# A change to a kernel

A Trainium2 kernel in raw Bass. Each change is traced through the code before it is run; then its result is given, and at the end why.

## The inputs

From the reference program:

~~~python
D_MODEL = 1024
BATCH = 1
SEQ = 128
DEPTH = 4
DEC_BATCH = 1
DEC_SEQ = 256
PAST_LEN = 128
GRID_W = 64
N_MIXERS = 3
N_GMLP_LAYERS = (DEPTH + 2) // 3
N_SSD_LAYERS = (DEPTH + 1) // 3
N_HGRN_LAYERS = DEPTH // 3
ALPHA = (2.0 * DEPTH) ** 0.25
BETA = (8.0 * DEPTH) ** -0.25
LN_EPS = 1e-5
GMLP_CHUNK = 128
GMLP_WIDTH = 2 * D_MODEL
GMLP_GROUPS = 8
GMLP_GROUP_DIM = GMLP_WIDTH // GMLP_GROUPS
SSD_INNER = 2 * D_MODEL
SSD_HEADDIM = 64
SSD_HEADS = SSD_INNER // SSD_HEADDIM
SSD_GROUPS = 4
SSD_STATE = 128
SSD_CONV = 3
SSD_CHUNK = 128
SSD_CONV_DIM = SSD_INNER + 2 * SSD_GROUPS * SSD_STATE
SSD_IN_DIM = SSD_INNER + SSD_CONV_DIM + 2 * SSD_HEADS
HGRN_HEADS = 8
HGRN_KDIM = 128
HGRN_VDIM = D_MODEL // HGRN_HEADS
HGRN_KW = HGRN_HEADS * HGRN_KDIM
HGRN_VW = HGRN_HEADS * HGRN_VDIM
HGRN_CHUNK = 64
HGRN_IN_DIM = 3 * HGRN_KW + 2 * HGRN_VW
N_EXPERTS = 16
N_EXPERT_GROUPS = 4
EXPERTS_PER_GROUP = N_EXPERTS // N_EXPERT_GROUPS
TOP_K = 2
D_EXPERT = 256
~~~

The reference program's inputs, by name, type and shape:

~~~text
x_prompt: float32 [1, 128, 1024]
x_sample: float32 [1, 256, 1024]
state_ssd: float32 [1, 1, 2, 32, 64, 128]
state_hgrn: float32 [1, 1, 2, 8, 128, 128]
c: float32 [1, 1024]
c_ctx: float32 [1024]
w_mod: float32 [4, 1024, 6144]
b_mod: float32 [4, 6144]
ln_g: float32 [4, 2, 1024]
ln_b: float32 [4, 2, 1024]
gmlp_w_in: float32 [2, 1024, 4096]
gmlp_ln_g: float32 [2, 2048]
gmlp_ln_b: float32 [2, 2048]
gmlp_w_s: float32 [2, 8, 128, 128]
gmlp_b_s: float32 [2, 8, 128]
gmlp_w_out: float32 [2, 2048, 1024]
ssd_w_in: float32 [1, 1024, 5184]
ssd_conv_w: float32 [1, 3, 3072]
ssd_conv_b: float32 [1, 3072]
ssd_dt_bias: float32 [1, 2, 32]
ssd_a_log: float32 [1, 2, 32]
ssd_d_skip: float32 [1, 32]
ssd_norm_g: float32 [1, 2048]
ssd_w_out: float32 [1, 2048, 1024]
hgrn_w_in: float32 [1, 1024, 5120]
hgrn_lb_logits: float32 [4, 2, 1024]
hgrn_norm_g: float32 [1, 128]
hgrn_w_out: float32 [1, 1024, 1024]
moe_w_router: float32 [1024, 16]
moe_b_router: float32 [16]
moe_w_gu: float32 [4, 16, 1024, 512]
moe_w_down: float32 [4, 16, 256, 1024]
~~~

## The kernel

This version passes the check below. Parts that the changes do not touch are left out, as marked.

~~~python
import math
from contextlib import ExitStack
import concourse.bass as bass
import numpy as np
from concourse import mybir
F32 = mybir.dt.float32
F32R = mybir.dt.float32r
U32 = mybir.dt.uint32
I32 = mybir.dt.int32
BF16 = mybir.dt.bfloat16
ALU = mybir.AluOpType
ACT = mybir.ActivationFunctionType
AX = mybir.AxisListType
P = 128
D = 1024
KD = D // P
LC, LS = 128, 256
T = LC + LS
NT = T // P
DEPTH = 4
ALPHA = (2.0 * DEPTH) ** 0.25
EPS = 1e-5
SEGS = ((0, 0, LC), (1, LC, T))
GW = 2 * D
NE, NG, EG = 16, 4, 4
DE = 256
SH, SP_, SG_, SN = 32, 64, 4, 128
SI = SH * SP_
SSD_IN = 2 * SI + 2 * SG_ * SN + 2 * SH
HH = 8
LEVELS = 7
BIG = 1e30
SUB = 1024
RAW = 4
RING = 8
SPL = 4
MODC = 6 * D // 256
MOD_GROUP = MODC // 6
START_MODS = 2 * MOD_GROUP
V_MODS = (0,) + (2,) * 6 + (0,)
PE_GROUPS = (1,)
# ... lines 42 to 47 stand in the diff
COL, _at = {}, 0
for _n, _w in COLS:
    COL[_n] = _at
    _at += _w
NCOL = _at
def moe_mods(l):
    n = MODC - 2 * MOD_GROUP
    return {j * STEPS // n: j for j in range(n)} if l + 1 < DEPTH else {}
def moe_order(l):
    mods, order = moe_mods(l), []
    for s in range(STEPS):
        order += [("A", s), ("B", s)] + ([("M", mods[s])] if s in mods else []) + ([("D", s - 1)] if s else [])
    return order + [("D", STEPS - 1)]
def stream_plan():
    places, rows, wide = {}, [], []
    def part(name, n, k=KD, w=False):
        for _ in range(n):
            places.setdefault(name, []).append(len(rows))
            rows.append(k)
            wide.append(w)
    for _ in range(MOD_GROUP):
        part(("mod", 0), 1, 0)
        part("mod by PE", 1, -2)
    places["mod", 0] += places["mod by PE"]
    for l in range(DEPTH):
        kind = ("gmlp", "ssd", "hgrn")[l % 3]
        outs, k = 8, 16
        if kind == "gmlp":
            for c in range(8):
                part(("mod", 0), 0 if l else V_MODS[c], 0)
                part((l, "v"), 1)
            part((l, "u"), 8)
        elif kind == "ssd":
            part((l, "dt"), 1); part((l, "xs"), 12); part((l, "z"), 8)
        else:
            part((l, "q"), 4)
            for c in range(8):
                part(("mod", l), 1 if c < MOD_GROUP else 0, 0)
                part((l, "f"), 1)
            part((l, "i"), 4); part((l, "g"), 4)
            outs, k = 4, KD
        for c in range(outs):
            for owner, _ in out_mods(l, c, outs):
                part(("mod", owner), 1, 0)
            part((l, "out"), 1, k)
        for what, _ in moe_order(l):
            part(("mod", l + 1) if what == "M" else (l, what), 1, 0 if what == "M" else -1, True)
    return places, rows, ring_slots(wide)
def ring_slots(wide):
    slots, fills, before, held, count, narrow, i = [], [], [], {}, [0] * RING, 0, 0
    for c, w in enumerate(wide):
        i = i + 1 if w and c and wide[c - 1] else 0
        s = i % RING if w else narrow % RAW
        if w and s < RAW:
            s = (narrow + s) % RAW
        if not w:
            narrow += 1
        slots.append(s)
        count[s] += 1
        fills.append(count[s])
        before.append(held.get(s) if s < RAW or i >= RING else None)
        held[s] = c
    return slots, fills, before
def out_mods(l, c, outs):
    todo = ([(l, MODC - MOD_GROUP + j) for j in range(MOD_GROUP)] if l % 3 < 2 else []) + \
           ([(l + 1, j) for j in range(MOD_GROUP)] if l + 1 < DEPTH else [])
    return todo[c * len(todo) // outs:(c + 1) * len(todo) // outs]
class Chain:
    def __init__(self, eng, sem):
        self.eng, self.sem, self.n = eng, sem, 0
    def link(self, ins):
        self.n += 1
        ins.then_inc(self.sem, 1)
        self.eng.wait_ge(self.sem, self.n)
def trunk(nc, A, O):
# ... lines 123 to 133 left out
    used = {c: n + 1 for n, c in enumerate(whole_at)}
    ctx = ExitStack()
    with ctx:
# ... lines 137 to 162 left out
        ones = fixed("ones", [P, P])
# ... lines 164 to 175 left out
        gbase = fixed("gbase", [P, NG])
        gover = fixed("gover", [P, NG])
        pcol = fixed("pcol", [P, NW])
# ... lines 179 to 201 left out
        thi = at("thi", [P, NT, D], F32R, hoff)
        tlo = at("tlo", [P, NT, D], F32R, hoff + 4 * KD * T)
        iota = ar("iota", [P, NW * P], F32, 36)
        ohi = ar("ohi", [P, NW, D], F32R, 0)
        olo = ar("olo", [P, NW, D], F32R, 24)
        spread = ar("spread", [P, NT, NW * P], F32R, 24)
        xg = ar("xg", [P, NW, KD, P], F32, 48)
        back = ar("back", [P, NW, T], F32R, 48)
        rt = ar("rt", [P, 16, NT, NE], F32, 72)
        rs = ar("rs", [P, 10, NT, NG], F32, 75)
        gone = ar("gone", [P, NT, NG], BF16, 75.5)
        gidx = ar("gidx", [P, 2], I32, 75.5625)
        slot = ar("slot", [P, NT], F32, 75.59375)
        cw8 = ar("cw8", [P, NT, 2 * EG], F32R, 75.625)
        cws = ar("cws", [P, NW, EG], F32, 75.75)
# ... lines 217 to 220 left out
        dslot = yr("dslot", [P, NT, P], F32, 7.5)
# ... lines 222 to 273 left out
        ps = ctx.enter_context(nc.psum_tensor("ps", [P, 8, 512], F32))
        def bank(b):
            return ps[:, b, 0:T]
        raw_in = [sem(f"raw_in{i}") for i in range(RING)]
        hst_out = [sem(f"hst_out{d}") for d in range(2)]
        names = """cols_in x_in consts_set hi_ready lo_ready sub_done w_sub wq_ready mac_step pe_mod_used mod_row mod_summed mod_read cond_ready
# ... lines 280 to 282 left out
            group_ready rank_done slot_ready spread_ready gid_ready cw_ready cws_done cws_ready dslot_ready srow_done srow_ready
            gather_done xg_ready moe_used sg_ready hid_ready hidt_done hidt_ready ohi_ready olo_ready back_ready moe_done
# ... lines 285 to 291 left out
        S = {n: sem(n) for n in names}
# ... lines 293 to 296 left out
        def _(sp):
# ... lines 298 to 337 left out
            for l in range(DEPTH):
# ... lines 339 to 391 left out
                for what, j in moe_order(l):
# ... lines 393 to 395 left out
                    w, e = divmod(j, EG)
                    if w >= NG and not first:
                        sp.wait_ge(S["gid_ready"], l + 1)
                        for i in range(NW - NG):
                            first[NG + i] = sp.value_load(gidx[0:1, i:i + 1], min_val=0, max_val=NE - EG)
                    one = slice(w * EG + e, w * EG + e + 1) if w < NG else bass.ds(first[w] + e, 1)
# ... lines 402 to 408 left out
        def sb(name, j=0):
            part = places[name]
            return 2 * part[j // 2] + j % 2 if j < 2 * len(part) else 2 * part[-1] + 2 + j - 2 * len(part)
# ... lines 412 to 421 left out
        def act_ssd(act, l, feed):
            for j in range(24):
# ... lines 424 to 440 left out
                act.activation(stg[:, j % 2, 1:LC + 1], ps[:, j % 4, 0:LC], ACT.Copy)
                act.activation(stg[:, j % 2, LC + 3:T + 3], ps[:, j % 4, LC:T], ACT.Copy).then_inc(S["stage_ready"], 1)
# ... lines 443 to 448 left out
            for n in range(15):
# ... lines 450 to 452 left out
                act.activation(dst, ps[:, 4 + n % 4, :], ACT.Copy).then_inc(S["xpose_read"], 1)
            for g in range(SG_):
                act.wait_ge(S["cb_done"], g + 1)
                act.activation(cb[:, :, :].rearrange("p t n -> p (t n)"), bank(6 + g % 2), ACT.Copy).then_inc(S["cb_read"], 1)
                for d in range(2):
                    act.wait_ge(S["st_done"], 4 * g + d + 1)
                    act.activation(sce[0][:, d, :, :].rearrange("p a b -> p (a b)"), ps[:, 4 + d, :], ACT.Copy).then_inc(S["stout_read"], 1)
# ... lines 460 to 480 left out
            for j in range(17):
                if j % 2 == 0 and j < 8:
                    feed(sb((l, "z"), SCAN_Z + j // 2) + 3)
                if j % 2 == 0 and 2 <= j < 10:
# ... lines 485 to 488 left out
                    act.activation(szt[:, f % 2, :], bank(f % 4), ACT.Silu).then_inc(S["z_act"], 1)
                if j:
# ... lines 491 to 495 left out
                    act.activation(syh[:, j - 1, :], sgy[:, (j - 1) % 2, :], ACT.Copy).then_inc(S["syh_ready"], 1)
            feed(sb((l, "out")) + 3)
            act.wait_ge(S["rms_done"], 16)
            act.activation(srr[:, :], bank(6), ACT.Sqrt, bias=eps[:, 0:1], scale=0.5).then_inc(S["rms_std"], 1)
# ... lines 500 to 518 left out
        def pe_ssd(pe, l, claim, release, full, by_token, out_tiles, product):
# ... lines 520 to 532 left out
            for j in range(24):
# ... lines 534 to 540 left out
                full(s, bank(j % 4), hh, hl)
                if j == 1:
# ... lines 543 to 551 left out
                    pe.matmul(ps[:, 5, 0:NT * 64], ones[:, :], dta[:, :, :].rearrange("p t h -> p (t h)"), start=True,
# ... lines 553 to 577 left out
            def z_half(f, part):
                s = sb((l, "z"), f)
                if part == 0:
                    pe.wait_ge(S["lo_ready"], nth[s] + 1)
                    claim(4 + f % 2, "gz_ready", f - f % 2 + 2)
                for k in range(4 * part, 4 * part + 4):
                    w = slice(k * P, (k + 1) * P)
                    ins = product(bank(4 + f % 2), whi[:, nth[s] % SPL, w], wlo[:, nth[s] % SPL, w], hh[:, k, :], hl[:, k, :],
                                  k == 0, k == KD - 1)
                if part:
                    ins.then_inc(S["sub_done"], 1)
            for g in range(SG_):
# ... lines 590 to 595 left out
                for j, (t, d) in enumerate(STATES):
# ... lines 597 to 631 left out
            def squares(j):
                pe.wait_ge(S["gsq_ready"], j + 1)
                pe.matmul(bank(6), mean_d[:, :], ssq[:, j % 2, :], start=(j == 0),
                          stop=(j == 15)).then_inc(S["rms_done"], 1)
            claim(6, "rms_std", 1)
            for j in range(16):
                if j % 2 == 0 and j < 8:
# ... lines 639 to 642 left out
                    full(s, bank(f % 4), hh, hl)
# ... lines 644 to 648 left out
        def dve_ssd(dve, l, link, start_residual, residual, out_chunk_mods, mod_take):
# ... lines 650 to 705 left out
            for g in range(SG_):
                if g:
                    y_out(6 * g - 1)
                for j, (t, d) in enumerate(STATES):
# ... lines 710 to 761 left out
            for m in range(KD):
                out_chunk_mods(l, m, 1)
                dve.wait_ge(S["sub_done"], nth[sb((l, "out"), 2 * m + 1)] + 1)
                link(dve.tensor_tensor(sout[:, m % 2, :], bank(m % 4), srr[:, :], ALU.mult))
# ... lines 766 to 768 left out
        def act_hgrn(act, l, feed):
# ... lines 770 to 772 left out
            for j in range(8):
# ... lines 774 to 776 left out
                act.activation(hq[:, j, :], bank(j % 4), ACT.Copy).then_inc(S["q_evac"], 1)
            for j in range(16):
# ... lines 779 to 781 left out
                act.activation(hk[:, j // 8, j % 8, :], bank(j % 4), ACT.Sigmoid).then_inc(S["f_act"], 1)
            for c in range(4):
# ... lines 784 to 786 left out
                for t in range(NT):
                    ins = act.activation(hv[:, t, c * 256:(c + 1) * 256], ps[:, 3 * (c % 2) + t, 0:256], ACT.Copy)
# ... lines 789 to 793 left out
            def head_over(h):
                act.wait_ge(S["o_done"], h + 1)
                act.activation(hq[:, h, :], bank(2), ACT.Copy)
                act.activation(hk[:, 1, h, :], bank(2), ACT.Square).then_inc(S["o_read"], 1)
# ... lines 798 to 812 left out
            def state_out(h, j):
# ... lines 814 to 816 left out
                act.activation(hsto[j][:, :], ps[:, 6 + j, 0:P], ACT.Copy).then_inc(S["stout_read"], 1)
# ... lines 818 to 823 left out
            for h in range(HH):
                more = h + 1 < HH
                for j in range(LEVELS):
# ... lines 827 to 831 left out
                    if j == 0:
                        if h:
                            act.wait_ge(S["sub_done"], nth[sb((l, "g"), h - 1)] + 1)
                            act.activation(hf[:, 0, h - 1, :], bank(GATE_BANK), ACT.Copy).then_inc(S["g_evac"], 1)
# ... lines 836 to 853 left out
            act.activation(hf[:, 0, HH - 1, :], bank(GATE_BANK), ACT.Silu).then_inc(S["hg_act"], 1)
            for d in range(2):
                act.wait_ge(hst_out[d], 16 * HH)
            for j in range(HH):
                act.wait_ge(S["hon_ready"], j + 1)
                act.activation(hoh[:, j, :], hon[:, j % 2, :], ACT.Copy).then_inc(S["hoh_ready"], 1)
# ... lines 860 to 916 left out
        def pe_hgrn(pe, l, claim, release, full, by_token, out_tiles, mod_sum, product):
            for part, n, name in (("q", 8, "q_evac"), ("f", 16, "f_act")):
                for j in range(n):
                    s = sb((l, part), j)
                    pe.wait_ge(S["lo_ready"], nth[s] + 1)
                    claim(j % 4, name, j + 1)
                    full(s, bank(j % 4), hh, hl, arrives=("hl_ready", 8 * l) if part == "q" and j == 0 else None)
                    if part == "f" and j == 2 * MOD_GROUP:
# ... lines 925 to 938 left out
            def gate_step(h, k):
# ... lines 940 to 945 left out
                ins = product(bank(GATE_BANK), whi[:, nth[s] % SPL, w], wlo[:, nth[s] % SPL, w], hh[:, k, :], hl[:, k, :], k == 0, k == KD - 1)
                if k == KD - 1:
                    ins.then_inc(S["sub_done"], 1)
            def square_sums(h):
                pe.wait_ge(S["o_read"], h + 1)
                for t in range(NT):
                    c = SUM_COL + t * HH + h
                    ins = pe.matmul(ps[:, 2, c:c + 1], hk[:, 1, h, toks(t)], ones[:, 0:1], start=True, stop=True)
# ... lines 954 to 1025 left out
        def dve_hgrn(dve, l, link, start_residual, residual, out_chunk_mods, mod_take, mod_chunk):
# ... lines 1027 to 1096 left out
            def pick(g):
# ... lines 1098 to 1100 left out
                src = bank(g % 2).rearrange("p (t n) -> p t n", t=NT)
# ... lines 1102 to 1134 left out
            for j in range(HH):
# ... lines 1136 to 1139 left out
                dve.scalar_tensor_tensor(out=hon[:, j % 2, :], in0=hq[:, j, :], scalar=c_("hng", 0), in1=bank(j % 4), op0=ALU.mult,
# ... lines 1141 to 1143 left out
            for m in range(KD):
                out_chunk_mods(l, m, 2)
                dve.wait_ge(S["sub_done"], nth[sb((l, "out"), m)] + 1)
                residual(l, m, bank(m % 4), 16)
# ... lines 1148 to 1173 left out
        @block.scalar
        def _(act):
            chain = Chain(act, S["act_step"])
            fed = [0]
            def high(n):
                s0 = order_of[n]
                split_waits(act, n)
                act.activation(split_sub(whi, s0), raw_sub(s0), ACT.Copy).then_inc(S["hi_ready"], 1)
            def feed(upto):
                first = min(upto - SPL + 1, NSUB)
                while fed[0] <= min(nth[first] + SPL - 1, nth[NSUB] - 1) and order_of[fed[0]] // 2 < first // 2 + RAW:
                    high(fed[0])
                    fed[0] += 1
            def layer_norm(q, last=False):
                for j in range(4):
                    act.wait_ge(S["diff_ready"], 4 * q + j + 1)
                    act.activation(sq[:, 2 * j:2 * j + 2, :], y[:, 2 * j:2 * j + 2, :], ACT.Square).then_inc(S["sq_ready"], 1)
                act.wait_ge(S["var_done"], q + 1)
                act.activation(std[:, :], bank(5), ACT.Sqrt, bias=eps[:, 0:1]).then_inc(S["std_ready"], 1)
                l, w = q // 2, q % 2
                for k in range(KD):
                    act.wait_ge(S["norm_ready"], 8 * q + k + 1)
                    act.activation(x[:, k, :], y[:, k, :], ACT.Identity, scale=c_("lng", (2 * l + w) * 8 + k),
                                   bias=c_("lnb", (2 * l + w) * 8 + k)).then_inc(S["x_ready"], 1)
                    if w and not last:
                        act.wait_ge(S["h32_ready"], 8 * (q + 1) + k + 1)
                        act.activation(hh[:, k, :], h32[:, k, :], ACT.Copy).then_inc(S["hh_ready"], 1)
            def gmlp(l):
                u = l // 3
                for c in range(8):
                    s = sb((l, "v"), 2 * c)
                    feed(s + 3)
                    act.wait_ge(S["sub_done"], nth[s] + 2)
                    for t in range(NT):
                        ins = act.activation(gv[:, t, c * 256:(c + 1) * 256], ps[:, 3 * (c % 2) + t, 0:256], ACT.Gelu)
                    ins.then_inc(S["v_evac"], 1)
                for t in range(NT):
                    act.wait_ge(S["gstat_done"], 3 * u + t + 1)
                    act.activation(grs[:, t, 0:1], gmv[:, t, 1:2], ACT.Sqrt, bias=eps[:, 0:1]).then_inc(S["gstd_done"], 1)
                def product_high(j):
                    act.wait_ge(S["s32_ready"], 16 * u + j + 1)
                    act.activation(gsh[:, j, :], gs32[:, j % 2, :], ACT.Copy).then_inc(S["sh_ready"], 1)
                for j in range(16):
                    s = sb((l, "u"), j)
                    feed(s + 3)
                    act.wait_ge(S["sub_done"], nth[s] + 1)
                    if j >= 4:
                        act.wait_ge(S["s32_ready"], 16 * u + j - 3)
                    act.activation(gu[:, j % 4, :], bank(j % 4), ACT.Gelu).then_inc(S["u_evac"], 1)
                    if j >= 3:
                        product_high(j - 3)
                for j in range(13, 16):
                    feed(sb((l, "out")) + 3)
                    product_high(j)
                for m in range(8):
                    feed(sb((l, "out"), 2 * m + 2) + 3)
            def experts(l):
                n0 = STEPS * l
                def tokens_high(i):
                    act.wait_ge(S["tok_done"], 6 * l + i + 1)
                    act.activation(thi[:, i % NT, (i // NT) * 512:(i // NT) * 512 + 512], ps[:, i % 4, :], ACT.Copy).then_inc(S["thi_ready"], 1)
                def hidden_over(s):
                    act.wait_ge(S["hidt_done"], n0 + s + 1)
                    if s >= 2:
                        act.wait_ge(S["moe_used"], used[places[l, "D"][s - 2]])
                    act.activation(hidt[:, s % 2, :, :].rearrange("p a n -> p (a n)"), ps[:, 2, (s % 2) * DE:(s % 2 + 1) * DE],
                                   ACT.Copy).then_inc(S["hidt_ready"], 1)
                def window_high(w):
                    act.wait_ge(S["moe_used"], used[places[l, "D"][EG * w + EG - 1]])
                    for h in range(2):
                        act.activation(ohi[:, w, 512 * h:512 * h + 512], ps[:, OUT_BANKS[w % 2][h], :], ACT.Copy).then_inc(S["ohi_ready"], 1)
                for i in range(NT):
                    tokens_high(i)
                act.wait_ge(S["router_done"], l + 1)
# ... lines 1248 to 1259 stand in the diff
                    act.wait_ge(S["moe_used"], used[places[l, "B"][s]])
# ... lines 1261 to 1266 stand in the diff
                window_high(NW - 1)
            act.wait_ge(S["cols_in"], 16)
            act.activation(cond[:, :, :].rearrange("p k c -> p (k c)"), c_("cond", 0, 16), ACT.Silu).then_inc(S["cond_ready"], 1)
            act.wait_ge(S["pe_mod_used"], MOD_GROUP)
            for h in range(2):
                ins = act.activation(mrow[0:2, 512 * h:512 * h + 512], ps[32 * h:32 * h + 2, 6, :], ACT.Copy)
            ins.then_inc(S["mod_row"], 1)
            feed(sb((0, "v")) + 1)
            for k in range(KD):
                act.wait_ge(S["h32_ready"], k + 1)
                act.activation(hh[:, k, :], h32[:, k, :], ACT.Copy).then_inc(S["hh_ready"], 1)
            feed(sb((0, "v")) + 3)
            for l in range(DEPTH):
                if l % 3 == 0:
                    gmlp(l)
                elif l % 3 == 1:
                    act_ssd(act, l, feed)
                else:
                    act_hgrn(act, l, feed)
                feed(sb((l, "A")) + 3)
                layer_norm(2 * l)
                experts(l)
                feed(end_of_experts(l) + 3)
                layer_norm(2 * l + 1, last=(2 * l + 1 == LN_LAST))
        @block.gpsimd
        def _(pool):
            chain = Chain(pool, S["pool_step"])
            fed = [0]
            def low(n):
                s0 = order_of[n]
                pool.wait_ge(S["hi_ready"], n + 1)
                pool.tensor_tensor(split_sub(wlo, s0), raw_sub(s0), split_sub(whi, s0).bitcast(F32),
                                   ALU.subtract).then_inc(S["lo_ready"], 1)
            def feed(upto):
                first = min(upto - SPL + 1, NSUB)
                while fed[0] <= min(nth[first] + SPL - 1, nth[NSUB] - 1) and order_of[fed[0]] // 2 < first // 2 + RAW:
                    low(fed[0])
                    fed[0] += 1
            def hidden_low(n):
                for k in range(KD):
                    pool.wait_ge(S["hh_ready"], 8 * n + k + 1)
                    pool.tensor_tensor(hl[:, k, :], h32[:, k, :], hh[:, k, :].bitcast(F32),
                                       ALU.subtract).then_inc(S["hl_ready"], 1)
            def gmlp(l):
                u = l // 3
                for j in range(16):
                    feed(min(sb((l, "u"), j) + 6, sb((l, "u"), 15) + 3))
                    pool.wait_ge(S["sh_ready"], 16 * u + j + 1)
                    pool.tensor_tensor(gsl[:, j, :], gs32[:, j % 2, :], gsh[:, j, :].bitcast(F32),
                                       ALU.subtract).then_inc(S["sl_ready"], 1)
            def experts(l):
                pool.wait_ge(S["sub_done"], nth[2 * places[l, "out"][-1] + 2])
                pool.iota(iota[:, :], [[1, NW * P]], base=0, channel_multiplier=0,
                          allow_small_or_imprecise_dtypes=True).then_inc(S["iota_ready"], 1)
            pool.memset(ones[:, :], 1.0)
            pool.memset(mean_d[:, :], 1.0 / D)
            pool.memset(ones_b[:, :], 1.0)
            pool.iota(gbase[:, :], [[P, NG]], base=0, channel_multiplier=0, allow_small_or_imprecise_dtypes=True)
            pool.iota(gover[:, :], [[-P, NG]], base=(NG - 1) * P, channel_multiplier=0, allow_small_or_imprecise_dtypes=True)
            pool.iota(pcol[:, :], [[P, NW]], base=0, channel_multiplier=1, allow_small_or_imprecise_dtypes=True)
            pool.memset(eps[:, :], EPS).then_inc(S["consts_set"], 1)
            feed(sb((0, "v")) + 1)
            hidden_low(0)
            feed(sb((0, "v")) + 3)
            pool.wait_ge(S["x_in"], 48)
            pool.wait_ge(S["const_in"], 16)
            pool.tensor_tensor(below[:, :], le0[:, :], ident[:, :], ALU.subtract).then_inc(S["below_set"], 1)
            for l in range(DEPTH):
                if l % 3 == 0:
                    gmlp(l)
                elif l % 3 == 1:
                    pool_ssd(pool, l, feed)
                else:
                    pool_hgrn(pool, l, feed)
# ... lines 1341 to 1346 left out
        def _(pe):
            release = {}
            def claim(b, name, value):
                if b in release:
                    pe.wait_ge(*release[b])
                release[b] = (S[name], value)
# ... lines 1353 to 1376 left out
            def mod_sum(group):
                pe.wait_ge(S["mac_step"], 16 * (group_of_mac(group) + 1))
                claim(7, "mod_read", group + 1)
                for j in range(KD):
                    for v in range(2):
                        ins = pe.matmul(ps[:, 7, 2 * j + v:2 * j + v + 1], macc[:, v, j * P:(j + 1) * P], ones[:, 0:1],
# ... lines 1383 to 1400 left out
            def mean_step(q, k):
# ... lines 1402 to 1404 left out
                ins = pe.matmul(bank(6), mean_d[:, :], y[:, k, :], start=(k == 0), stop=(k == KD - 1))
                if k == KD - 1:
                    ins.then_inc(S["mean_done"], 1)
            def variance(q):
                claim(5, "std_ready", q + 1)
                for k in range(KD):
                    pe.wait_ge(S["sq_ready"], 4 * q + k // 2 + 1)
                    ins = pe.matmul(bank(5), mean_d[:, :], sq[:, k, :], start=(k == 0), stop=(k == KD - 1))
                ins.then_inc(S["var_done"], 1)
            def out_tiles(l, rhi, rlo, halves, ready, count):
                q = 2 * l
                for m in range(KD):
                    claim(m % 4, "y_ready", 8 * q + m + 1)
                    for h in range(halves):
                        s = sb((l, "out"), halves * m + h)
                        pe.wait_ge(S["lo_ready"], nth[s] + 1)
                        full(s, bank(m % 4), rhi, rlo, 8 * h, h == 0, h == halves - 1, None if m else (ready, count + 8 * h))
                    for group in sums_after(l, m):
                        mod_sum(group)
                    if m:
                        mean_step(q, m - 1)
                mean_step(q, KD - 1)
            def gmlp(l):
                u = l // 3
                for c in range(8):
                    s = sb((l, "v"), 2 * c)
                    pe.wait_ge(S["lo_ready"], nth[s] + 2)
                    for t in range(NT):
                        claim(3 * (c % 2) + t, "v_evac", 8 * u + c + 1)
                    by_token(s, [ps[:, 3 * (c % 2) + t, 0:256] for t in range(NT)], None if c else l)
                    if l == 0 and c in (2, 4, 6):
                        mod_sum(1 + c // 2)
                def mix(j):
                    pe.wait_ge(S["v_norm"], 3 * u + 3)
                    claim(4 + j % 2, "a_ready", 16 * u + j + 1)
                    for t in range(NT):
                        ins = pe.matmul(ps[:, 4 + j % 2, t * P:(t + 1) * P], gv[:, t, j * P:(j + 1) * P], gws[:, j // 2, :],
                                        start=True, stop=True)
                    ins.then_inc(S["mix_done"], 1)
                for j in range(16):
                    s = sb((l, "u"), j)
                    pe.wait_ge(S["lo_ready"], nth[s] + 1)
                    claim(j % 4, "u_evac", 16 * u + j + 1)
                    full(s, bank(j % 4), hh, hl)
                    if j == 0:
                        pe.wait_ge(S["gmlp_in"], 32 * (u + 1))
                        for h in range(2):
                            claim(6 + h, "rows_read", 2 * u + h + 1)
                            if h:
                                pe.wait_ge(S["mod_read"], 6 * l + 5)
                            pe.matmul(ps[:, 6 + h, :], ones[:, :], gws[:, 4 * h:4 * h + 4, :],
                                      start=True, stop=True).then_inc(S["rows_done"], 1)
                    if j % 2 and j >= 3:
                        mix(j - 3)
                        mix(j - 2)
                mix(14)
                mix(15)
                pe.wait_ge(S["rows_read"], 2 * u + 2)
                out_tiles(l, gsh, gsl, 2, "sl_ready", 16 * u)
            def experts(l):
                n0, q, mods = STEPS * l, 2 * l + 1, moe_mods(l)
                for t in range(NT):
                    claim(4 + t, "route_ready", l + 1)
                def to_tokens(half):
                    for t in range(NT):
                        i = NT * half + t
                        claim(i % 4, "tlo_ready", 2 * NT * l + i + 1)
                        for k in range(4):
                            ins = pe.transpose(ps[:, i % 4, k * P:(k + 1) * P], h32[:, 4 * half + k, toks(t)], ident[:, :])
                        ins.then_inc(S["tok_done"], 1)
                if l == 0:
                    pe.wait_ge(S["router_in"], 16)
                    pe.wait_ge(S["below_set"], 1)
                for k in range(KD):
                    pe.wait_ge(S["h32_ready"], 8 * q + k + 1)
                    for t in range(NT):
                        ins = pe.matmul(ps[:, 4 + t, 0:NE], h32[:, k, toks(t)], wrt[:, k, :], start=(k == 0), stop=(k == KD - 1))
                    if k == KD - 1:
                        ins.then_inc(S["router_done"], 1)
                    if k == 4:
                        to_tokens(0)
                to_tokens(1)
                pe.wait_ge(S["group_ready"], l + 1)
                claim(4, "slot_ready", l + 1)
                for t in range(NT):
                    for u in range(t + 1):
                        pe.matmul(ps[:, 4, 4 * t:4 * t + 4], (below if u == t else ones_b)[:, :], gone[:, u, :], start=(u == 0), stop=(u == t))
                for u in range(NT):
                    ins = pe.matmul(ps[:, 4, 12:16], ones_b[:, :], gone[:, u, :], start=(u == 0), stop=(u == NT - 1))
# ... lines 1494 to 1518 stand in the diff
                def hidden_over(s):
                    pe.wait_ge(S["hid_ready"], n0 + s + 1)
                    if s == 0:
                        claim(2, "hidt_ready", n0 + STEPS)
                    elif s >= 2:
                        pe.wait_ge(S["hidt_ready"], n0 + s - 1)
                    for i in range(2):
                        ins = pe.transpose(ps[:, 2, (s % 2) * DE + i * P:(s % 2) * DE + (i + 1) * P], hid[:, s % 2, i * P:(i + 1) * P], ident[:, :])
                    ins.then_inc(S["hidt_done"], 1)
                def gate_up(s):
                    w, e = divmod(s, EG)
                    claim(s % 2, "hid_ready", n0 + s + 1)
                    for k in range(KD):
                        what = "AB"[k // 4]
                        if k % 4 == 0:
                            chunk_in(pe, places[l, what][s])
                        ins = pe.matmul(ps[:, s % 2, :], xg[:, w, k, :], whole(what, s, 4)[:, k % 4, :], start=(k == 0), stop=(k == KD - 1))
                        if k % 4 == 3:
                            ins.then_inc(S["moe_used"], 1)
                        if s and k == 5:
                            hidden_over(s - 1)
                def down(s):
                    w, e = divmod(s, EG)
                    chunk_in(pe, places[l, "D"][s])
                    pe.wait_ge(S["hidt_ready"], n0 + s + 1)
                    if e == 0:
                        for h in range(2):
                            claim(OUT_BANKS[w % 2][h], "olo_ready", 2 * (NW * l + w) + h + 1)
                    for k in range(2):
                        for h in range(2):
# ... lines 1549 to 1560 stand in the diff
                down(STEPS - 1)
                pe.wait_ge(S["back_ready"], NW * (l + 1))
                for m in range(KD):
                    claim(m % 3, "y_ready", 8 * q + m + 1)
                    for w in range(NW):
                        if m == 0:
                            pe.wait_ge(S["olo_ready"], 2 * (NW * l + w + 1))
                        pe.matmul(bank(m % 3), ohi[:, w, m * P:(m + 1) * P], back[:, w, :], start=(w == 0), stop=False)
                        ins = pe.matmul(bank(m % 3), olo[:, w, m * P:(m + 1) * P], back[:, w, :], start=False, stop=(w == NW - 1))
                    ins.then_inc(S["moe_done"], 1)
                    if m:
                        mean_step(q, m - 1)
                mean_step(q, KD - 1)
            pe.wait_ge(S["consts_set"], 1)
            pe.wait_ge(S["cond_ready"], 1)
            claim(6, "mod_row", 1)
            for j in range(MOD_GROUP):
                mod_product(0, MOD_GROUP + j, 6)
            pe.wait_ge(S["x_in"], 48)
            mod_sum(0)
            mod_turn(1)
            for l in range(DEPTH):
                if l % 3 == 0:
                    gmlp(l)
                elif l % 3 == 1:
                    pe_ssd(pe, l, claim, release, full, by_token, out_tiles, product)
                else:
                    pe_hgrn(pe, l, claim, release, full, by_token, out_tiles, mod_sum, product)
                variance(2 * l)
                experts(l)
                variance(2 * l + 1)
        @block.vector
        def _(dve):
            chain = Chain(dve, S["dve_step"])
            link = chain.link
            def mod_chunk(m):
                q, steps = m % MOD_GROUP, 4 * (MOD_GROUP * group_of_mac(m // MOD_GROUP) + m % MOD_GROUP)
                c = mod_at[steps // 4]
                chunk_in(dve, c)
                w = ring[:, slot_of[c], :].rearrange("p (k n) -> p k n", k=2)
                if m == 0:
                    dve.wait_ge(S["cond_ready"], 1)
                elif q == 0:
                    dve.wait_ge(S["mod_summed"], m // MOD_GROUP)
                for k in range(2):
                    for v in range(2):
                        by = cond[:, 2 * q + k, v:v + 1]
                        if q == 0 and k == 0:
                            ins = dve.tensor_scalar(macc[:, v, :], w[:, k, :], by, None, ALU.mult)
                        else:
                            dve.wait_ge(S["mac_step"], steps + 2 * k + v - 1)
                            ins = dve.scalar_tensor_tensor(out=macc[:, v, :], in0=w[:, k, :], scalar=by, in1=macc[:, v, :],
                                                           op0=ALU.mult, op1=ALU.add)
                        ins.then_inc(S["mac_step"], 1)
            def mod_take(group):
                l, g = divmod(group, 6)
                dve.wait_ge(S["mod_summed"], group + 1)
                dve.tensor_tensor(mods[:, l % 2, 8 * g:8 * g + 8, :], ps[:, 7, 0:16].rearrange("p (j c) -> p j c", c=2),
                                  c_("bmod", 48 * l + 8 * g, 8).unsqueeze(2).to_broadcast([P, 8, 2]), ALU.add).then_inc(S["mod_read"], 1)
            def out_chunk_mods(l, m, tiles):
                if m % tiles == 0:
                    for owner, q in out_mods(l, m // tiles, KD // tiles):
                        mod_chunk(MODC * owner + q)
            def prepare_scale(l, which):
                par, sc, sh = (l % 2, 32, 24) if which == 0 else ((l + 1) % 2, 8, 0)
                dve.wait_ge(S["mod_read"], 6 * l + 5 + (6 if which else 0))
                g = c_("lng", (2 * l + which) * 8, 8).unsqueeze(2).to_broadcast([P, KD, 2])
                b = c_("lnb", (2 * l + which) * 8, 8).unsqueeze(2).to_broadcast([P, KD, 2])
                link(dve.tensor_scalar(cmod[:, 0, :, :], mods[:, par, sc:sc + 8, :], 1.0, None, ALU.add))
                link(dve.tensor_tensor(cmod[:, 1, :, :], cmod[:, 0, :, :], b, ALU.mult))
                link(dve.tensor_tensor(cmod[:, 1, :, :], cmod[:, 1, :, :], mods[:, par, sh:sh + 8, :], ALU.add))
                link(dve.tensor_tensor(cmod[:, 0, :, :], cmod[:, 0, :, :], g, ALU.mult))
            def modulate(src, k):
                for c, a, b in SEGS:
                    ins = dve.tensor_scalar(h32[:, k, a:b], src[:, k, a:b], cmod[:, 0, k, c:c + 1], cmod[:, 1, k, c:c + 1],
                                            ALU.mult, ALU.add)
                ins.then_inc(S["h32_ready"], 1)
            def layer_norm(q, last=False):
# ... lines 1639 to 1642 left out
                for j in range(4):
                    dve.tensor_tensor(y[:, 2 * j:2 * j + 2, :], y[:, 2 * j:2 * j + 2, :],
                                      bank(6).unsqueeze(1).to_broadcast([P, 2, T]), ALU.subtract).then_inc(S["diff_ready"], 1)
# ... lines 1646 to 1661 left out
            def gmlp(l):
# ... lines 1663 to 1684 left out
                for j in range(16):
# ... lines 1686 to 1689 left out
                    dve.scalar_tensor_tensor(out=gat[:, :].rearrange("p (t n) -> p t n", t=NT),
                                             in0=bank(4 + j % 2).rearrange("p (t n) -> p t n", t=NT),
# ... lines 1692 to 1701 left out
                for m in range(KD):
                    out_chunk_mods(l, m, 1)
                    dve.wait_ge(S["sub_done"], nth[sb((l, "out"), 2 * m + 1)] + 1)
                    residual(l, m, bank(m % 4), 16)
                    for group in sums_after(l, m):
                        mod_take(group)
            def route(l):
                v = lambda n: rt[:, n, :, :]
                g4 = lambda n: rt[:, n, :, 0:NG]
                one = lambda n: rt[:, n, :, 0]
                flat = lambda n: rt[:, n, :, :].rearrange("p t (g e) -> p (t g) e", e=EG)
# ... lines 1713 to 1718 left out
                link(dve.tensor_reduce(rt[:, 4, :, 0:NG], pairs.rearrange("p (t g) e -> p t g e", g=NG), AX.X, ALU.max))
# ... lines 1720 to 1726 left out
                first_max(g4(4), 5, "gkey", NG, g4(6))
# ... lines 1728 to 1733 left out
                rank = ps[:, 4, 0:NT * NG].rearrange("p (t g) -> p t g", g=NG)
                link(dve.tensor_scalar(row(0), ps[:, 4, 12:16], float(P), None, ALU.is_gt))
                link(dve.scalar_tensor_tensor(out=row(0), in0=ps[:, 4, 12:16], scalar=2.0 * P, in1=row(0), op0=ALU.is_gt, op1=ALU.add))
                link(dve.tensor_tensor_scan(row(1), ones[:, 0:NG], row(0), 0.0, ALU.mult, ALU.add))
                link(dve.tensor_tensor(row(2), row(1), row(0), ALU.subtract))
                link(dve.scalar_tensor_tensor(out=row(2), in0=row(2), scalar=float(P), in1=gover[:, :], op0=ALU.mult, op1=ALU.add))
                link(dve.scalar_tensor_tensor(out=sv(3), in0=rank, scalar=P - 0.5, in1=row(2).unsqueeze(1).to_broadcast([P, NT, NG]),
                                              op0=ALU.is_gt, op1=ALU.mult))
                link(dve.tensor_tensor(sv(3), sv(3), rank, ALU.add))
                link(dve.tensor_tensor(sv(3), sv(3), gbase[:, :].unsqueeze(1).to_broadcast([P, NT, NG]), ALU.add))
# ... lines 1744 to 1747 left out
                for t in range(NT):
                    dve.tensor_scalar(spread[:, t, :], iota[:, :], slot[:, t:t + 1], None, ALU.is_equal).then_inc(S["spread_ready"], 1)
                dve.wait_ge(S["x_ready"], 8 * (2 * l + 2))
                dve.tensor_tensor(dslot[:, :, :], ident[:, :].unsqueeze(1).to_broadcast([P, NT, P]),
                                  slot[:, :].unsqueeze(2).to_broadcast([P, NT, P]), ALU.mult).then_inc(S["dslot_ready"], 1)
                for i in range(NW - NG):
                    link(dve.tensor_scalar(rs[:, 4, i, :], row(1), float(i), None, ALU.is_le))
                link(dve.tensor_reduce(rs[:, 5, 0, 0:2], rs[:, 4, 0:2, :], AX.X, ALU.add))
                dve.tensor_scalar(gidx[:, :], rs[:, 5, 0, 0:2], NG - 1.0, float(EG), ALU.min, ALU.mult).then_inc(S["gid_ready"], 1)
                ing = g4(6).unsqueeze(3).to_broadcast([P, NT, NG, EG])
                e4 = lambda n: rt[:, n, :, :].rearrange("p t (g e) -> p t g e", e=EG)
                link(dve.tensor_tensor(e4(7), e4(1), ing, ALU.mult))
                link(dve.tensor_scalar(g4(8), g4(6), -1.0, BIG, ALU.add, ALU.mult))
                link(dve.tensor_tensor(e4(7), e4(7), g4(8).unsqueeze(3).to_broadcast([P, NT, NG, EG]), ALU.add))
# ... lines 1762 to 1769 left out
                link(dve.tensor_reduce(sv(6), rt[:, 12, :, :].rearrange("p t (g e) -> p t e g", e=EG), AX.X, ALU.add))
                link(dve.tensor_copy(cw8[:, :, 0:EG], sv(6)))
                dve.tensor_tensor(cw8[:, :, EG:2 * EG], sv(6), cw8[:, :, 0:EG].bitcast(F32), ALU.subtract).then_inc(S["cw_ready"], 1)
            def tokens_low(l, i):
                dve.wait_ge(S["thi_ready"], 2 * NT * l + i + 1)
                a = slice((i // NT) * 512, (i // NT) * 512 + 512)
                dve.tensor_tensor(tlo[:, i % NT, a], ps[:, i % 4, :], thi[:, i % NT, a].bitcast(F32), ALU.subtract).then_inc(S["tlo_ready"], 1)
            def experts(l):
# ... lines 1778 to 1782 left out
                dve.wait_ge(S["cws_done"], l + 1)
                dve.tensor_reduce(cws[:, :, :], ps[:, 5, 0:2 * EG * NW].rearrange("p (w h e) -> p w e h", h=2, e=EG), AX.X,
                                  ALU.add).then_inc(S["cws_ready"], 1)
                dve.wait_ge(S["srow_done"], l + 1)
                dve.tensor_copy(srow[:, :], bank(6)).then_inc(S["srow_ready"], 1)
                dve.wait_ge(S["cws_ready"], l + 1)
                def window_low(w):
                    for h in range(2):
                        dve.wait_ge(S["ohi_ready"], 2 * (NW * l + w) + h + 1)
                        dve.tensor_tensor(olo[:, w, 512 * h:512 * h + 512], ps[:, OUT_BANKS[w % 2][h], :],
                                          ohi[:, w, 512 * h:512 * h + 512].bitcast(F32), ALU.subtract).then_inc(S["olo_ready"], 1)
                for s in range(STEPS):
                    w, e = divmod(s, EG)
# ... lines 1796 to 1806 left out
                    if 3 * EG + 2 <= s < 3 * EG + 2 + NW:
                        i = s - 3 * EG - 2
                        if i == 0:
                            dve.wait_ge(S["srow_ready"], l + 1)
                            dve.wait_ge(S["moe_used"], used[places[l, "B"][3 * EG - 1]])
# ... lines 1812 to 1815 left out
                window_low(NW - 1)
                dve.wait_ge(S["moe_used"], used[places[l, "D"][STEPS - 1]])
                start_residual(2 * l + 1)
                for m in range(KD):
                    dve.wait_ge(S["moe_done"], 8 * l + m + 1)
                    residual(l, m, bank(m % 3), 40)
# ... lines 1822 to 1865 left out
def kernel(**inputs):
# ... lines 1867 to 1871 left out
    gkey = np.arange(NG, 0, -1, dtype=np.float32)
# ... lines 1873 to 1905 left out
~~~

## The check

Each version is built for the chip and then run in the instruction-level simulator with its race detector on. The run must end, and the outputs must be finite and agree with the reference within bounds. A version can fail by a data race, a semaphore race, a deadlock, NaN or inf, wrong values, a read of memory that it has not written, or a refusal by the build. The simulator fills memory that was never written with NaN and refuses most reads of bytes that still belong to an earlier tile.

## Change 1, to the kernel above

~~~diff
--- before.py
+++ after.py
@@ -42,6 +42,7 @@
 EARLY = 3
 NW = 6
 STEPS = NW * EG
+FIRST_W = 2
 COLS = [("bmod", DEPTH * 48), ("lng", DEPTH * 16), ("lnb", DEPTH * 16), ("glng", 32), ("glnb", 32),
         ("convw", 72), ("convb", 24), ("dskip", 16), ("sng", 16), ("lbl", 64), ("hng", 1), ("cond", 16),
         ("dtb", 64), ("alog", 64), ("brout", 16), ("gkey", NG), ("ekey", NE)]
@@ -1248,12 +1249,11 @@
                 act.activation(rt[:, 0, :, :], ps[:, 4:4 + NT, 0:NE], ACT.Sigmoid).then_inc(S["route_ready"], 1)
                 for i in range(NT, 2 * NT):
                     tokens_high(i)
+                def gathered(k, a, b, at_bank, n):
+                    act.wait_ge(S["gather_done"], 16 * l + n + 1)
+                    act.activation(xg[:, a:b, k, :], ps[:, at_bank, 0:(b - a) * P].rearrange("p (w n) -> p w n", n=P), ACT.Copy).then_inc(S["xg_ready"], 1)
                 for k in range(KD):
-                    act.wait_ge(S["gather_done"], 16 * l + 2 * k + 1)
-                    act.activation(xg[:, 0:NG, k, :], ps[:, 2 * (k % 2), :].rearrange("p (w n) -> p w n", n=P), ACT.Copy).then_inc(S["xg_ready"], 1)
-                    act.wait_ge(S["gather_done"], 16 * l + 2 * k + 2)
-                    act.activation(xg[:, NG:NW, k, :], ps[:, 2 * (k % 2) + 1, 0:(NW - NG) * P].rearrange("p (w n) -> p w n", n=P),
-                                   ACT.Copy).then_inc(S["xg_ready"], 1)
+                    gathered(k, 0, FIRST_W, k % 4, k)
                 for s in range(STEPS):
                     if s:
                         hidden_over(s - 1)
@@ -1261,6 +1261,9 @@
                     if s >= 2:
                         act.wait_ge(S["hid_ready"], n0 + s - 1)
                     act.activation(sg[:, s % 2, :], ps[:, s % 2, 0:DE], ACT.Silu).then_inc(S["sg_ready"], 1)
+                    if s < KD // 2:
+                        for k in (2 * s, 2 * s + 1):
+                            gathered(k, FIRST_W, NW, (6, 3)[k % 2], KD + k)
                     if s and s % EG == 0:
                         window_high(s // EG - 1)
                 hidden_over(STEPS - 1)
@@ -1494,25 +1497,26 @@
                 ins.then_inc(S["rank_done"], 1)
                 pe.wait_ge(S["tlo_ready"], 2 * NT * (l + 1))
                 pe.wait_ge(S["spread_ready"], NT * (l + 1))
+                def gather(k, a, b, at_bank, n):
+                    claim(at_bank, "xg_ready", 16 * l + n + 1)
+                    for t in range(NT):
+                        pe.matmul(ps[:, at_bank, 0:b - a], thi[:, t, k * P:(k + 1) * P], spread[:, t, a:b], start=(t == 0), stop=False)
+                        ins = pe.matmul(ps[:, at_bank, 0:b - a], tlo[:, t, k * P:(k + 1) * P], spread[:, t, a:b], start=False,
+                                        stop=(t == NT - 1))
+                    ins.then_inc(S["gather_done"], 1)
                 for k in range(KD):
-                    for part, (a, b) in enumerate(((0, NG * P), (NG * P, NW * P))):
-                        at_bank = 2 * (k % 2) + part
-                        claim(at_bank, "xg_ready", 16 * l + 2 * k + part + 1)
+                    gather(k, 0, FIRST_W * P, k % 4, k)
+                def slot_weights():
+                    pe.wait_ge(S["cw_ready"], l + 1)
+                    claim(5, "cws_ready", l + 1)
+                    for w in range(NW):
                         for t in range(NT):
-                            pe.matmul(ps[:, at_bank, 0:b - a], thi[:, t, k * P:(k + 1) * P], spread[:, t, a:b], start=(t == 0), stop=False)
-                            ins = pe.matmul(ps[:, at_bank, 0:b - a], tlo[:, t, k * P:(k + 1) * P], spread[:, t, a:b], start=False,
+                            ins = pe.matmul(ps[:, 5, 2 * EG * w:2 * EG * (w + 1)], spread[:, t, w * P:(w + 1) * P], cw8[:, t, :], start=(t == 0),
                                             stop=(t == NT - 1))
-                        ins.then_inc(S["gather_done"], 1)
-                pe.wait_ge(S["cw_ready"], l + 1)
-                claim(5, "cws_ready", l + 1)
-                for w in range(NW):
-                    for t in range(NT):
-                        ins = pe.matmul(ps[:, 5, 2 * EG * w:2 * EG * (w + 1)], spread[:, t, w * P:(w + 1) * P], cw8[:, t, :], start=(t == 0),
-                                        stop=(t == NT - 1))
-                ins.then_inc(S["cws_done"], 1)
-                pe.wait_ge(S["dslot_ready"], l + 1)
-                claim(6, "srow_ready", l + 1)
-                pe.matmul(bank(6), ones[:, :], dslot[:, :, :].rearrange("p t n -> p (t n)"), start=True, stop=True).then_inc(S["srow_done"], 1)
+                    ins.then_inc(S["cws_done"], 1)
+                    pe.wait_ge(S["dslot_ready"], l + 1)
+                    claim(6, "srow_ready", l + 1)
+                    pe.matmul(bank(6), ones[:, :], dslot[:, :, :].rearrange("p t n -> p (t n)"), start=True, stop=True).then_inc(S["srow_done"], 1)
                 def whole(what, s, k):
                     c = places[l, what][s]
                     return ring[:, slot_of[c], :].rearrange("p (k n) -> p k n", k=k)
@@ -1549,12 +1553,18 @@
                             ins = pe.matmul(ps[:, OUT_BANKS[w % 2][h], :], hidt[:, s % 2, k, :], whole("D", s, 2)[:, k, 512 * h:512 * h + 512],
                                             start=(e == 0 and k == 0), stop=(e == EG - 1 and k == 1))
                     ins.then_inc(S["moe_used"], 1)
-                pe.wait_ge(S["xg_ready"], 16 * (l + 1))
-                pe.wait_ge(S["cws_ready"], l + 1)
+                pe.wait_ge(S["xg_ready"], 16 * l + KD)
                 for s in range(STEPS):
+                    if s == FIRST_W * EG:
+                        pe.wait_ge(S["xg_ready"], 16 * (l + 1))
                     gate_up(s)
+                    if s == 0:
+                        slot_weights()
                     if s:
                         down(s - 1)
+                    if s < KD // 2:
+                        for k in (2 * s, 2 * s + 1):
+                            gather(k, FIRST_W * P, NW * P, (6, 3)[k % 2], KD + k)
                         if s - 1 in mods and mods[s - 1] % MOD_GROUP == MOD_GROUP - 1:
                             mod_sum(6 * (l + 1) + 1 + mods[s - 1] // MOD_GROUP)
                 hidden_over(STEPS - 1)
~~~

### Trace

1. The diff, hunk by hunk.
- Constants: `FIRST_W = 2`.
- ACT `experts`: the sixteen copies into `xg` become eight `gathered(k, 0, FIRST_W, k % 4, k)` before the step loop.
- ACT step loop: for s < 4, two more each, `gathered(k, FIRST_W, NW, (6, 3)[k % 2], KD + k)`.
- PE `experts`: `gather` takes a bank and a number n. Eight gathers of 256 columns use banks 0 to 3. The cw8 and dslot matmuls (banks 5 and 6) move into `slot_weights`.
- PE step loop: the first wait is `xg_ready` 16l+8, and s == 8 waits for 16(l+1). `slot_weights` follows `gate_up(0)`. The late gathers (banks 6 and 3) stand under `if s < KD // 2:`, and the unchanged `mod_sum` lines now follow them at the same depth.

2. Constants. KD = 8, NW = 6, EG = 4, STEPS = 24. FIRST_W covers steps 0 to 7, which read `xg` windows 0 and 1. Step 8 is the first to read window 2, and its wait covers all sixteen copies.

3. First gathers at l = 0. k = 0 to 7 use banks 0,1,2,3,0,1,2,3 with n = 0 to 7. `claim` stores the release (`xg_ready`, n+1). For k = 4 on bank 0, PE waits for `xg_ready` >= 1, and ACT's first copy raises it. ACT waits for `gather_done` >= n+1. Both queues run n in the same order. A size of (2-0)*128 = 256 fp32 matches the copy's `0:(b - a) * P`. These counts agree.

4. Late gathers. Width (768-256) = 512 fp32 fills one bank exactly. k = 0 and 1 at s = 0 have n = 8 and 9, and k = 6 and 7 at s = 3 have n = 14 and 15. In total `gather_done` and `xg_ready` rise by 16 per layer, matching 16l. k = 0 claims bank 6, whose release is (`srow_ready`, l+1) from `slot_weights`. DVE raises it after `dve.wait_ge(S["srow_done"], l + 1)`. k = 1 claims bank 3, released by `xg_ready` 4.

5. Could ACT and PE wait on each other here? ACT at s = 0 waits for `moe_used` of B[0], copies `sg`, then waits for `gather_done` 9 and 10. PE issues those after `gate_up(0)` and `slot_weights`, and needs `cws_ready` and `srow_ready` only where it next claims banks 5 and 6. DVE makes both from matmuls already issued. At s = 1, ACT's `hidden_over(0)` needs `hidt_done` from `gate_up(1)`. `down(0)` then waits for `hidt_ready`, and the gathers follow. No cycle arises among these lines.

6. Do the late gathers read overwritten bytes? `spread` lies at 24 to 33 KiB and `olo` at 24 to 48. `olo` window 0 is written after `ohi_ready`, which follows `moe_used` of D[3]. `down(3)` is issued at s = 4, after the last gather at s = 3. The Trainium skill's TensorE page states that MATMULs start and complete in program order, so the reads are finished. `back` at 48 to 57 overlays `xg` windows 0 to 2 only after B[11]. `OUT_BANKS` is left out. Were its window 0 pair to contain 3 or 6, the gather at s = 1 on that bank would wait at its `claim` for an `olo_ready` that comes only after `down(3)`, and the printed lines do not settle which banks the pair holds. The neighbours of `dslot` in `yr` are likewise left out.

7. Which trips reach `mod_sum`? The old text had `if s - 1 in mods ...` inside `if s:`, after `down(s - 1)`. The context lines keep their indentation, one level inside the nearest `if`, which is now `if s < KD // 2:`. It therefore runs for s = 0 to 3 only.
`moe_mods(l)`: MODC = 24, MOD_GROUP = 4, n = 16, and the keys are j*24//16: j=0→0, 1→1, 2→3, 3→4, 4→6, 5→7, 6→9, 7→10, 8→12, 9→13, 10→15, 11→16, 12→18, 13→19, 14→21, 15→22. The test needs j % 4 == 3, so s - 1 is 4, 10, 16 or 22, and s is 5, 11, 17 or 23. None is below 4. At s = 0 the key -1 is absent. At s = 1 and 2, j = 0 and 1; at s = 3, s - 1 = 2 is absent. `mod_sum` is never called in `experts`.

8. Does another caller supply groups 7 to 10? These are 6(l+1)+1+j//4 for l = 0. `gmlp` at l = 0 calls `mod_sum(1 + c // 2)` for groups 2, 3 and 4. `sums_after` serves the out phase, and `out_mods` there streams group 5 of layer 0 and group 6. The chunks of groups 7 to 10 are streamed in `moe_order(0)` as "M" and do not exist earlier.

9. Who needs them? `mod_chunk` at the first chunk of a group does `dve.wait_ge(S["mod_summed"], m // MOD_GROUP)`. For j = 4, m = 24+4+4 = 32, so the wait is for 8. Groups 0 to 6 give 7, and group 7's sum was to be the eighth. The DVE call in the step loop is in left-out lines, but a second consumer is printed: `prepare_scale(0, 1)` waits for `mod_read` >= 0+5+6 = 11. `mod_read` rises in `mod_take`, which waits for `mod_summed` >= group+1.

10. Could PE advance elsewhere and raise the count? The end of PE's `experts(0)` waits for `back_ready` and `olo_ready`, which come from the DVE step loop and the `window_low(NW - 1)` after it. With DVE held at the chunk wait around step 6, `hid_ready` and `olo_ready` stop, and PE stops with them. Even past that point, `h32` for layer 1 needs `mod_read` 11, and no matmul of layer 1 can start without it. The cycle does not depend on the schedule.

11. Weighing. The gather reordering has consistent counts and widths. The unseen `OUT_BANKS` and `yr` neighbours leave a possible fault. The certain fault is the lost `mod_sum` of groups 7 to 10 in layer 0's experts: DVE waits for a `mod_summed` value nobody raises, and PE, ACT and the DMA queue stop behind it. The forecast is a deadlock.

Verdict before the run: it deadlocks (chance of passing: 2 in 100).

### Result

The version deadlocked.

~~~text
DeadlockException: Deadlock detected!
simulate(): machine quiescent with 18 timeline(s) still parked — deadlock:
  core 0 I-17527: parked on SemWait { wait: SyncWait { sync_type: semaphore, id: 121, ant_name: Some("mod_summed"), wait_mode: sem_ge_imm, wait_value: Some(8), wait_reg: None }, receive_overhead_ns: 7 }
  core 0 I-2164: parked on SemWait { wait: SyncWait { sync_type: semaphore, id: 171, ant_name: Some("hidt_done"), wait_mode: sem_ge_imm, wait_value: Some(8), wait_reg: None }, receive_overhead_ns: 4 }
  core 0 I-340: parked on SemWait { wait: SyncWait { sync_type: semaphore, id: 118, ant_name: Some("mac_step"), wait_mode: sem_ge_imm, wait_value: Some(116), wait_reg: None }, receive_overhead_ns: 0 }
  core 0 I-4802: parked on SemWait { wait: SyncWait { sync_type: semaphore, id: 113, ant_name: Some("hi_ready"), wait_mode: sem_ge_imm, wait_value: Some(49), wait_reg: None }, receive_overhead_ns: 35 }
[cut]
~~~

## Trying a fix

Steps 7 and 9 of the trace found this fault. I-17527 waits for `mod_summed` 8, step 9's value at m = 32, which the skipped `mod_sum(7)` should supply. The repair must run `mod_sum` for every matching s, outside `if s < KD // 2:`; at s = 0 the key -1 is absent.

~~~diff
--- before.py
+++ after.py
@@ -1566,6 +1566,6 @@
                         for k in (2 * s, 2 * s + 1):
                             gather(k, FIRST_W * P, NW * P, (6, 3)[k % 2], KD + k)
-                        if s - 1 in mods and mods[s - 1] % MOD_GROUP == MOD_GROUP - 1:
-                            mod_sum(6 * (l + 1) + 1 + mods[s - 1] // MOD_GROUP)
+                    if s - 1 in mods and mods[s - 1] % MOD_GROUP == MOD_GROUP - 1:
+                        mod_sum(6 * (l + 1) + 1 + mods[s - 1] // MOD_GROUP)
                 hidden_over(STEPS - 1)
                 down(STEPS - 1)
~~~

The sums return at s = 5, 11, 17 and 23, after `down(s - 1)` as before, and the late gathers end at s = 3. The wait for `hidt_done` 8 places ACT at s = 8, so all late gathers and window 0's output passed without a lock, which speaks against a bank conflict there. The remaining risk is an overlay in left-out lines, for instance around `dslot`, or a race in a later layer. A pass is likely. Chance of passing: 86 in 100.

The patched version passed the check.

The pass confirms that PE emits the missing sums and that no second fault lay behind them in the simulator; the patched version was not run on a chip. The patch cures the fault and gives up nothing: the late gathers keep their banks and steps, and no sum falls on a step with a late gather. The two lines could equally stand inside `if s:`, after `down(s - 1)`.

## Why change 1 failed

The rule is in the code: a `wait_ge` needs enough increments to reach its value, and Python indentation decides on which trips they are emitted. Before the change `if s:` owned the `mod_sum` lines, so they were reached on every later trip. A chip would hang too; the Trainium skill's page on debugging hangs names unsatisfiable semaphore waits as a cause.

The trace in hindsight. Step 7 decided it, with steps 8 and 9 giving the count of 7 against 8. Step 4 is false in "bank 3, released by `xg_ready` 4": `gather(7, ...)` claims bank 3 again with n = 7, so at l = 0 the stored release is 8. This changes nothing in the outcome. Step 6 left `OUT_BANKS` and the `yr` neighbours open, on left-out lines; the patched version keeps the late gathers on banks 6 and 3 and passes, so the simulator shows no fault there, which settles nothing about a chip. Step 9's choice of `mod_chunk` as the waiting line is not settled by the message: `mod_take(7)` would wait for the same `mod_summed` 8, and the DVE calls in the step loop are left out. Either way the missing increment is that of `mod_sum(7)`.

To carry over. When a new `if` is inserted above unchanged lines in a loop, check which condition now owns those lines, then list the trips on which they still run and count their semaphore increments against the consumers' waits.
